# A change to a kernel

A Trainium2 kernel in Tile for eight cores. Each change is traced through the code before it is run; then its result is given, and at the end why.

## The inputs

From the reference program:

~~~python
D_MODEL = 1024
BATCH = 1
SEQ = 512
DEPTH = 2
N_MIXERS = 2
FOURIER_GROUPS = 4
FOURIER_GROUP_DIM = D_MODEL // FOURIER_GROUPS
RET_HEADS = 4
RET_QK_DIM = D_MODEL // RET_HEADS
RET_V_DIM = 2 * RET_QK_DIM
RET_CHUNK = 128
ROPE_BASE = 10000.0
D_FF = -(-8 * D_MODEL // (3 * 256)) * 256
EPS = 1e-6
kernel_name = "hybrid_fourier_retention_adaln_encoder"
_drawn_inputs = setup_float32
def setup_float32(seed: int = 0) -> dict:
    key = jax.random.key(0)
    ks = jax.random.split(key, 14)
    D, F = D_MODEL, D_FF
    n_four = len(range(0, DEPTH, N_MIXERS))
    n_ret = len(range(1, DEPTH, N_MIXERS))
    ret_in_w = 2 * RET_HEADS * RET_QK_DIM + 2 * RET_HEADS * RET_V_DIM
    ret_v_w = RET_HEADS * RET_V_DIM
    nrm = lambda k, shape, s: jax.random.normal(k, shape, jnp.float32) * s
    return {
        "x": nrm(ks[0], (BATCH, SEQ, D), 1.0),
        "c": nrm(ks[1], (BATCH, D), 1.0),
        "w_ada": nrm(ks[2], (DEPTH, D, 6 * D), 0.5 * D ** -0.5),
        "b_ada": nrm(ks[3], (DEPTH, 6 * D), 0.01),
        "norm_mix_g": 1.0 + nrm(ks[4], (DEPTH, D), 0.02),
        "norm_ffn_g": 1.0 + nrm(ks[5], (DEPTH, D), 0.02),
        "w_fourier_out": nrm(ks[6], (n_four, D, D), D ** -0.5),
        "w_ret_in": nrm(ks[7], (n_ret, D, ret_in_w), D ** -0.5),
        "w_ret_out": nrm(ks[8], (n_ret, ret_v_w, D), ret_v_w ** -0.5),
        "w_ffn_in": nrm(ks[9], (DEPTH, D, 2 * F), D ** -0.5),
        "w_ffn_out": nrm(ks[10], (DEPTH, F, D), F ** -0.5),
        "final_norm_g": 1.0 + nrm(ks[11], (D,), 0.02),
        "w_ada_final": nrm(ks[12], (D, 2 * D), 0.5 * D ** -0.5),
        "b_ada_final": nrm(ks[13], (2 * D,), 0.01),
    }
def setup_float32(seed=0):
    import zlib
    import numpy as np
    out = dict(_drawn_inputs(seed))
    spreads = {}
    factors = {'b_ada': 3.445,
     'norm_mix_g': 6.683,
     'norm_ffn_g': 6.915,
     'final_norm_g': 2.977,
     'b_ada_final': 4.284}
    for name, (base, spread) in spreads.items():
        noise = np.random.default_rng([zlib.crc32(name.encode()), seed]).standard_normal(out[name].shape)
        drawn = base * np.exp(spread * noise) if base else spread * noise
        out[name] = __import__('jax').numpy.asarray(drawn.astype(out[name].dtype))
    for name, factor in factors.items():
        out[name] = (out[name] * factor).astype(out[name].dtype)
    return out
def setup_inputs():
    return {k: jnp.asarray(v).astype(jnp.bfloat16) for k, v in setup_float32(0).items()}
~~~

## The kernel

This version passes the check below.

~~~python
from contextlib import ExitStack
import numpy as np
import ml_dtypes
import concourse.bass as bass
from concourse import mybir
from concourse.replica_groups import get_cc_xor_peer_info
BF = mybir.dt.bfloat16
F32 = mybir.dt.float32
I32 = mybir.dt.int32
ACT = mybir.ActivationFunctionType
ALU = mybir.AluOpType
GROUPS = [list(range(8))]
EPS = 1e-6
FT = [(0, 128), (128, 128), (256, 96)]
def input_shard_spec():
    all3 = ("core_a", "core_b", "hbm")
    return {
        "c": (None, all3),
        "x": (None, None, all3),
        "w_fourier_out": (None, ("core_a", "core_b"), None),
        "w_ada": (None, all3, None),
        "w_ada_final": (all3, None),
        "w_ffn_out": (None, all3, None),
        "w_ret_out": (None, ("core_a", "core_b"), None),
    }
def _tables():
    bf = ml_dtypes.bfloat16
    common = np.zeros((128, 128 + 2 * 514))
    common[:, 0:128] = np.eye(128)
    freq = np.concatenate([np.arange(0, 257, 2), np.arange(1, 256, 2)])
    th = 2 * np.pi * ((np.arange(256)[:, None] * freq[None, :]) % 512) / 512
    st = np.concatenate([np.cos(th), np.sin(th)], 1) / np.sqrt(512.0)
    common[:, 128:] = st.reshape(2, 128, 514).transpose(1, 0, 2).reshape(128, 1028)
    common = common.astype(bf)
    n = np.arange(256)
    ang = 2 * np.pi * ((n[:, None] * n[None, :]) % 256) / 256
    dft = np.stack([np.cos(ang), -np.sin(ang)], 0) / 16.0
    dft = dft.reshape(2, 2, 128, 2, 128).transpose(3, 2, 1, 0, 4).reshape(2, 128, 512).astype(bf)
    inv = 10000.0 ** (-np.arange(128) / 128.0)
    lgf = np.log1p(-np.exp2(-5.0 - np.arange(4)))
    lgb = lgf[::-1]
    mask = np.zeros((8, 128, 2, 4, 128))
    rope = np.zeros((8, 128, 2, 2, 128))
    j = np.arange(128)
    toks = lambda e, a: 64 * (j // 16) + 32 * a + 16 * e + j % 16
    for c in range(8):
        h, e = c // 2, c % 2
        for a in range(2):
            q = toks(e, a)
            for st, (sa, se) in enumerate([(0, e), (0, 1 - e), (1, e), (1, 1 - e)]):
                d = q[None, :] - toks(se, sa)[:, None]
                mask[c, :, a, st] = np.exp(np.abs(d) * np.where(d >= 0, lgf[h], lgb[h])) / 16.0
            rope[c, :, a, 0] = np.cos(q[None] * inv[:, None])
            rope[c, :, a, 1] = np.sin(q[None] * inv[:, None])
    rett = np.concatenate([mask.reshape(8, 128, 1024), rope.reshape(8, 128, 512)], 2).astype(bf)
    return common, dft, rett
def kernel(tc, ins, outs):
    nc = tc.nc
    out = outs[0]
    common_np, dft_np, ret_np = _tables()
    common_d = nc.inline_tensor(common_np, name="tab_common")
    dft_d = nc.inline_tensor(dft_np, name="tab_dft")
    ret_d = nc.inline_tensor(ret_np, name="tab_ret")
    with tc.sbuf_pool(name="sb", bufs=1) as sb, tc.sbuf_pool(name="xp", bufs=1) as xp, tc.sbuf_pool(
        name="wk", bufs=2
    ) as wk, tc.psum_pool(name="pm", bufs=5) as pmain, tc.psum_pool(name="pq", bufs=3) as psmall, ExitStack() as stack:
        T = lambda name, shape, dt=BF, tag=None: sb.tile(shape, dt, name=name, tag=tag or name)
        W = lambda name, shape, dt=BF, tag=None: wk.tile(shape, dt, name=name, tag=tag or name)
        PM = lambda shape, dt=F32: pmain.tile(shape, dt, name="psm", tag="m")
        PQ = lambda shape, dt=F32: psmall.tile(shape, dt, name="psq", tag="s")
        mm = nc.tensor.matmul
        V, A = nc.vector, nc.scalar
        def load(dst, src, on=None, eng=None):
            d = (eng or nc.sync).dma_start(out=dst, in_=src)
            if on is not None:
                after(d, on)
            return d
        def after(d, on):
            tc.add_manual_dep(
                d.ins, on.ins.name, mybir.DependencyInfo(mybir.DependencyClass.Sync, mybir.DependencyReason.DATA), reason="load order"
            )
        inflight = []
        def paced(dst, src, on):
            d = load(dst, src, on)
            n = 2 if 3 <= len(inflight) < 10 else 3
            if len(inflight) >= n:
                after(d, inflight[-n])
            inflight.append(d)
        ada = [T(f"ada{l}", [128, 6144]) for l in range(2)]
        ccol = T("ccol", [128, 1])
        A.preload_act_table_set("silu_and_others")
        xg = T("xg", [128, 4, 128])
        load(xg[:], ins["x"][0].rearrange("(a p) d -> p a d", p=128))
        load(ccol[:], ins["c"][0].rearrange("(p o) -> p o", o=1), eng=nc.scalar)
        for o in (0, 1024):
            load(ada[0][:, o : o + 1024], ins["w_ada"][0, :, o : o + 1024])
        vec1 = T("vec1", [64, 128])
        vec2 = T("vec2", [88, 128])
        ident_t = T("ident_t", [128, 128])
        ident = ident_t[:]
        load(vec1[0:48, :], ins["b_ada"][0].rearrange("(a p) -> a p", p=128), eng=nc.scalar)
        load(ident_t[:], common_d[:, 0:128], eng=nc.scalar)
        load(vec1[48:64, :], ins["norm_mix_g"].rearrange("l (a p) -> (l a) p", p=128), eng=nc.gpsimd)
        load(vec2[0:48, :], ins["b_ada"][1].rearrange("(a p) -> a p", p=128), eng=nc.gpsimd)
        load(vec2[48:64, :], ins["norm_ffn_g"].rearrange("l (a p) -> (l a) p", p=128), eng=nc.gpsimd)
        load(vec2[64:80, :], ins["b_ada_final"].rearrange("(a p) -> a p", p=128), eng=nc.gpsimd)
        load(vec2[80:88, :], ins["final_norm_g"].rearrange("(a p) -> a p", p=128), eng=nc.gpsimd)
        wfo = T("wfo", [128, 2, 1024])
        wfo_src = ins["w_fourier_out"][0].rearrange("(a p) d -> p a d", p=128)
        load(wfo[:, :, 0:512], wfo_src[:, :, 0:512])
        pid = nc.sync.partition_id()
        hd = pid // 2
        dft_t = T("dft_t", [128, 2, 2, 128])
        seqt = T("seqt", [128, 2, 514])
        wfi, wfx = [], []
        for l in range(2):
            wfi.append(T(f"wfi{l}", [128, 2, 8, 352], tag=("wfi0", "ada0")[l]))
            wfx.append(T(f"wfx{l}", [128, 3, 1024], tag=f"wfx{l}"))
        wadaf = T("wadaf", [128, 2048], tag="wfx0")
        wq = T("wq", [128, 8, 256])
        wkk = T("wkk", [128, 8, 256])
        wv = T("wv", [128, 8, 512])
        wg = T("wg", [128, 8, 512])
        wro = T("wro", [128, 4, 1024], tag="wfi0")
        rett = T("rett", [128, 1536])
        rsrc = ins["w_ret_in"][0].rearrange("(a p) f -> p a f", p=128)
        wsrc = ins["w_ret_out"][0].rearrange("(a p) d -> p a d", p=128)
        def load_ffn_in(l, t, on=None, k0=0, k1=8, load=load):
            src = ins["w_ffn_in"][l].rearrange("(a p) f -> p a f", p=128)
            load(wfi[l][:, t, k0:k1], src[:, k0:k1, bass.ds(pid * 352 + 2816 * t, 352)], on)
        def load_ffn_out(l, on=None, load=load):
            for m in range(2):
                load(wfx[l][:, m, :], ins["w_ffn_out"][l, 128 * m : 128 * m + 128, :], on)
            load(wfx[l][0:96, 2, :], ins["w_ffn_out"][l, 256:352, :], on)
        def load_wg(k, on):
            load(wg[:, k : k + 4], rsrc[:, k : k + 4, bass.ds(hd * 512 + 4096, 512)], on)
        def loads_after(stage, on):
            if stage == "ss":
                load(dft_t[:].rearrange("p k s i -> p (k s i)"), dft_d[bass.ds(pid % 2, 1)].rearrange("o p f -> (o p) f"), on)
                load(seqt[:], common_d[:, 128:1156].rearrange("p (k f) -> p k f", k=2))
                load(ada[0][:, 2048:3072], ins["w_ada"][0, :, 2048:3072])
                load(wfo[:, :, 512:1024], wfo_src[:, :, 512:1024])
            elif stage == "msa":
                load(ada[0][:, 3072:4096], ins["w_ada"][0, :, 3072:4096], on)
            elif stage == "msb":
                load(ada[0][:, 4096:5120], ins["w_ada"][0, :, 4096:5120], on)
                load_ffn_in(0, 0, on, 0, 4)
            elif stage == "oa":
                load(ada[0][:, 5120:6144], ins["w_ada"][0, :, 5120:6144], on)
            elif stage == "oa2":
                load_ffn_in(0, 0, on, 4, 8)
            elif stage == "ob":
                for k0, k1 in ((0, 2), (2, 5), (5, 8)):
                    load_ffn_in(0, 1, on, k0, k1)
            elif stage == "h0b":
                load_ffn_out(0, on)
                load(ada[1][:, 0:2048], ins["w_ada"][1, :, 0:2048], on)
            elif stage == "h0":
                for k in (0, 4):
                    load(wv[:, k : k + 4], rsrc[:, k : k + 4, bass.ds(hd * 512 + 2048, 512)], on)
            elif stage == "y0a":
                load(wkk[:], rsrc[:, :, bass.ds(hd * 256 + 1024, 256)], on)
                load(wq[:], rsrc[:, :, bass.ds(hd * 256, 256)], on)
                load_wg(0, on)
            elif stage == "hra":
                load(rett[:], ret_d[bass.ds(pid, 1)].rearrange("o p f -> (o p) f"), on)
            elif stage == "y0b":
                load_wg(4, on)
                for o in range(2048, 5120, 1024):
                    paced(ada[1][:, o : o + 1024], ins["w_ada"][1, :, o : o + 1024], on)
            elif stage == "hr":
                for k in range(4):
                    paced(wro[:, k], wsrc[:, k], on)
            elif stage == "kv":
                for k in (0, 4):
                    load_ffn_in(1, 0, on, k, k + 4, paced)
                paced(ada[1][:, 5120:6144], ins["w_ada"][1, :, 5120:6144], on)
                for o in (0, 1024):
                    paced(wadaf[:, o : o + 1024], ins["w_ada_final"][:, o : o + 1024], on)
                for k in (0, 4):
                    load_ffn_in(1, 1, on, k, k + 4, paced)
            elif stage == "rrb":
                load_ffn_out(1, on)
        warm_t = T("warm_t", [128, 512])
        V.memset(warm_t[:], 0.0)
        ones = T("ones", [128, 128])
        V.memset(ones[:], 1.0 / 1024.0)
        ones2 = T("ones2", [128, 128])
        V.memset(ones2[:], 1.0 / 512.0)
        epsc = T("epsc", [128, 1], F32)
        V.memset(epsc[:], EPS)
        X = lambda name, shape, dt=BF: xp.tile(shape, dt, name=name)
        ssx = X("ssx", [128, 8, 4], F32)
        xx = X("xx", [128, 8, 64])
        mra = [X("mra0", [128, 8, 2], F32), X("mra1", [128, 8, 16], F32)]
        mrg = [X(f"mrg{i}", [128, 8, 8], F32) for i in range(2)]
        mrs = X("mrs", [128, 8, 16], F32)
        mrb1 = X("mrb1", [128, 8, 24], F32)
        mrc1 = X("mrc1", [128, 8, 24], F32)
        hx = {n: [[X(f"{n}{a}{h}", [128, 8, 4, 32]) for h in range(2)] for a in range(2)] for n in ("h0_", "hr_", "hf_")}
        yx = {n: [[X(f"{n}{a}{h}", [128, 8, 128]) for h in range(2)] for a in range(2)] for n in ("ym_", "y0_", "y1_")}
        for n, a in (("ym_", 0), ("y1_", 1)):
            yx[n][a][1:] = [X(f"{n}{a}{h}", [128, 8, 64]) for h in (1, 2)]
        rr = [[X(f"rr{a}{h}", [128, 8, 64]) for h in range(2)] for a in range(2)]
        kp = [X(f"kp{a}", [128, 256]) for a in range(2)]
        vp = [X(f"vp{a}", [128, 512]) for a in range(2)]
        fx = [X(f"fin{a}", [128, 8, 256]) for a in range(2)]
        pairs = sum(hx.values(), []) + sum(yx.values(), []) + rr
        dsts = [ssx, xx] + mra + mrg + [mrs, mrb1, mrc1] + sum(pairs, []) + kp + vp + fx
        shared = [["h0_10", "h0_11"], ["hf_10", "hf_11"], ["fin0", "fin0b"], ["kp0", "vp0", "vp1", "kp1"]]
        names = [d.name for d in dsts] + [f.name + "b" for f in fx]
        group_of = {n: g for g in shared for n in g}
        first_of = {n: group_of[n][0] if n in group_of else n for n in names}
        firsts = sorted(set(first_of.values()), key=names.index)
        cc = stack.enter_context(tc.collective(replica_groups=GROUPS, shared_outs=[d[:] for d in dsts], sems=len(firsts)))
        sem_of = {n: cc.sems[firsts.index(first_of[n])] for n in names}
        sent = {}
        def arrives(key, inc, view):
            g = group_of.get(key, [key])
            sent[key] = (inc, view)
            if key == g[-1]:
                cc.wait_inc(sem_of[key], sum(sent[n][0] for n in g), acquire=[sent[n][1] for n in g])
        def exchange(dst, src, **pat):
            view, key = dst if isinstance(dst, tuple) else (dst[:], dst.name)
            arrives(key, cc.remote_dma_broadcast_einops(view, src[:], remote_sem=sem_of[key], **pat), view)
        def gather(dst, src):
            exchange(dst, src, repeat="R p f -> S p R f")
        def alltoall(dst, src):
            exchange(dst, src, rearrange="R P S F -> S P R F")
        def to_peer(dst, src):
            sem = sem_of[dst.name]
            for arm in tc.SwitchCoreId([mybir.EngineType.Pool], n=512):
                p = get_cc_xor_peer_info(arm.logical, 1, node_id_4=arm.node_id_4)
                cc.remote_dma(
                    dst[:], src[:], remote_sem=sem, pid=p.peer_pid, routing_id=p.peer_routing_id, dma_engine_mask=p.peer_dma_mask
                )
            arrives(dst.name, 16, dst[:])
        stack.enter_context(
            tc.manual_schedule(engines={mybir.EngineType.PE, mybir.EngineType.Activation, mybir.EngineType.DVE})
        )
        voff = (nc.vector.partition_id() % 2) * 16
        def warm(n):
            p = PM([128, 256])
            for _ in range(n):
                mm(p[:], lhsT=warm_t[:, 0:128], rhs=warm_t[:, 0:256], start=True, stop=True)
        def table_log():
            A.preload_act_table_set("natural_log_exp_and_others")
        def table_silu():
            A.preload_act_table_set("silu_and_others")
        def rsqrt(x, v, scale=1.0):
            A.activation(out=x[:], in_=v[:], func=ACT.Ln, scale=scale, bias=epsc[:, 0:1])
            A.activation(out=x[:], in_=x[:], func=ACT.Exp, scale=-0.5)
        warm(18)
        csil = T("csil", [128, 1])
        def partial_mods(n, parts):
            pr = PQ([128, n])
            cols = [w[:, o : o + 128] for w in parts for o in range(0, w.shape[1], 128)]
            for m, w in enumerate(cols):
                mm(pr[:, m : m + 1], lhsT=w, rhs=csil[:], start=True, stop=True)
            return pr
        def mods(recv, parts, bias):
            n = recv.shape[2]
            s = T("s_" + recv.name, [128, n], F32)
            i = V.tensor_add(out=s[:], in0=partial_mods(n, parts)[:], in1=bias)
            gather(recv, s)
            return i
        def mod_sum(dst, recv):
            return V.tensor_reduce(out=dst, in_=recv.rearrange("p r m -> p m r"), axis=mybir.AxisListType.X, op=ALU.add)
        ss = T("ss", [128, 4], F32)
        for t in range(4):
            if t < 2:
                junk = W("junk", [128, 128], tag="t1")
                A.activation(out=junk[:], in_=xg[:, t, :], func=ACT.Square, accum_out=ss[:, t : t + 1])
            else:
                junk = W("junkv", [128, 128], tag="sq")
                last = V.scalar_tensor_tensor(
                    out=junk[:], in0=xg[:, t, :], scalar=1.0, in1=xg[:, t, :], op0=ALU.mult, op1=ALU.mult, accum_out=ss[:, t : t + 1]
                )
        gather(ssx, ss)
        loads_after("ss", last)
        A.activation(out=csil[:], in_=ccol[:], func=ACT.Silu)
        table_log()
        pvec = PM([128, 64], BF)
        nc.tensor.transpose(pvec[:], vec1[:], ident[0:64, 0:64])
        pm0 = partial_mods(16, [ada[0][:, 0:2048]])
        px = PM([128, 512], BF)
        for t in range(4):
            nc.tensor.transpose(px[:, 128 * t : 128 * t + 128], xg[:, t, :], ident)
        xsend = T("xsend", [128, 8, 64])
        r = T("r", [128, 4], F32)
        mod_sum(r[:], ssx[:])
        negr = T("negr", [128, 4], F32)
        rsqrt(r, r, 1.0 / 1024.0)
        vt = T("vt", [128, 152], F32)
        vb = T("vb", [128, 152], F32)
        vt1, vt2 = vt[:, 0:128], vt[:, 128:152]
        def vectors(o, p):
            cols = slice(o, o + p.shape[1])
            V.tensor_copy(out=vt[:, cols], in_=p[:])
            V.tensor_scalar(out=vb[:, cols], in0=vt[:, cols], scalar1=0.125, scalar2=None, op0=ALU.mult)
        vectors(0, pvec)
        vbg = T("vbg", [128, 8], F32)
        V.scalar_tensor_tensor(out=vbg[:], in0=vb[:, 8:16], scalar=0.125, in1=vt1[:, 48:56], op0=ALU.add, op1=ALU.mult)
        s0 = T("s0", [128, 8, 2], F32)
        t0 = T("t0", [128, 8], F32)
        V.tensor_tensor(out=t0[:], in0=pm0[:, 8:16], in1=vt1[:, 48:56], op=ALU.mult)
        V.tensor_add(out=s0[:, :, 0], in0=pm0[:, 0:8], in1=vb[:, 0:8])
        last = V.tensor_add(out=s0[:, :, 1], in0=t0[:], in1=vbg[:])
        alltoall(mra[0], s0)
        loads_after("msa", last)
        V.tensor_scalar(out=negr[:], in0=r[:], scalar1=-1.0, scalar2=None, op0=ALU.mult)
        xs = T("xs", [128, 6, 128])
        for i, k in enumerate([0, 1, 2, 3, 2, 3]):
            f = (r if i < 4 else negr)[:, k : k + 1]
            if i in (0, 1, 2):
                A.activation(out=xs[:, i, :], in_=xg[:, k, :], func=ACT.Copy, scale=f)
            else:
                V.tensor_scalar(out=xs[:, i, :], in0=xg[:, k, :], scalar1=f, scalar2=None, op0=ALU.mult)
        fold = T("fold", [128, 2, 1024])
        def fold_mm(s, o):
            p = PM([128, 512])
            for k in range(2):
                mm(p[:], lhsT=dft_t[:, k, s, :], rhs=wfo[:, k, 512 * o : 512 * o + 512], start=(k == 0), stop=(k == 1))
            return fold[:, s, 512 * o : 512 * o + 512], p[:]
        for s in range(2):
            dst, src = fold_mm(s, 0)
            A.copy(out=dst, in_=src)
        A.copy(out=xsend[:].rearrange("p s t -> p (s t)"), in_=px[:])
        alltoall(xx, xsend)
        mod0 = T("mod0", [128, 48], F32)
        mod1 = T("mod1", [128, 48], F32)
        modf = T("modf", [128, 16], F32)
        def gs_of(name, sc, ng):
            g = T(name, [128, 8], F32)
            V.scalar_tensor_tensor(out=g[:], in0=sc, scalar=1.0, in1=ng, op0=ALU.add, op1=ALU.mult)
            return g
        ps = []
        for s in range(2):
            p = PM([128, 258])
            for par, (o, n) in enumerate([(0, 129), (129, 128)]):
                for k in range(4):
                    mm(
                        p[:, o : o + n], lhsT=xs[:, k + 2 * par * (k // 2), :], rhs=seqt[:, k % 2, 257 * s + o : 257 * s + o + n],
                        start=(k == 0), stop=(k == 3),
                    )
            ps.append(p)
            if s == 0:
                pm0 = partial_mods(8, [ada[0][:, 2048:3072]])
        shg = T("shg", [128, 4], F32)
        mod_sum(shg[:, 0:2], mra[0][:])
        V.tensor_scalar(out=shg[:, 2:3], in0=shg[:, 1:2], scalar1=-1.0, scalar2=None, op0=ALU.mult)
        sg0 = T("s_mrg0", [128, 8], F32)
        loads_after("msb", V.tensor_add(out=sg0[:], in0=pm0[:], in1=vb[:, 16:24]))
        gather(mrg[0], sg0)
        pvec = PQ([128, 88], BF)
        nc.tensor.transpose(pvec[:], vec2[:], ident[0:88, 0:88])
        folds = [fold_mm(s, 1) for s in range(2)]
        gm = T("gm", [128, 2, 512])
        part = lambda v, a: v.rearrange("p b (r a i) -> p b r a i", r=4, a=2)[:, :, :, a, :]
        direct = lambda s, a: part(ps[s][:, 0:258].rearrange("p (b i) -> p b i", b=2)[:, :, 0:128], a)
        mirror = lambda s, a: part(ps[s][:, 1:257].rearrange("p (b i) -> p b i", b=2)[:, :, ::-1], a)
        lower = lambda s, a: part(gm[:, s, 0:256].rearrange("p (i b) -> p b i", b=2), a)
        upper = lambda s, a: part(gm[:, s, 256:512].rearrange("p (i b) -> p b i", b=2), a)
        for a in range(2):
            V.tensor_scalar(out=lower(0, a), in0=direct(0, a), scalar1=shg[:, 1:2], scalar2=None, op0=ALU.mult)
            if a == 0:
                A.activation(out=lower(1, a), in_=direct(1, a), func=ACT.Copy, scale=shg[:, 1:2])
                V.scalar_tensor_tensor(
                    out=gm[:, 0, 0:1], in0=shg[:, 0:1], scalar=512.0**0.5, in1=gm[:, 0, 0:1], op0=ALU.mult, op1=ALU.add
                )
            V.tensor_scalar(out=upper(0, a), in0=mirror(0, a), scalar1=shg[:, 1:2], scalar2=None, op0=ALU.mult)
            if a == 0:
                A.activation(out=upper(1, a), in_=mirror(1, a), func=ACT.Copy, scale=shg[:, 2:3])
                for dst, src in folds:
                    A.copy(out=dst, in_=src)
            else:
                V.tensor_scalar(out=lower(1, a), in0=direct(1, a), scalar1=shg[:, 1:2], scalar2=None, op0=ALU.mult)
                V.tensor_scalar(out=upper(1, a), in0=mirror(1, a), scalar1=shg[:, 2:3], scalar2=None, op0=ALU.mult)
        mod_sum(mod0[:, 16:24], mrg[0][:])
        vectors(64, pvec)
        vbb = T("vbb", [128, 48], F32)
        identf = T("identf", [128, 128], F32)
        gmt = gm[:].rearrange("p s (r a t) -> p s r a t", r=8, a=2)
        def fourier_out(a, c0=0, c1=8):
            ends = (3, 5, 7) if a == 0 else (3, 7)
            for c in range(c0, c1):
                p = PM([128, 8, 32])
                for s in range(2):
                    mm(p[:], lhsT=fold[:, s, 128 * c : 128 * c + 128], rhs=gmt[:, s, :, a, :], start=(s == 0), stop=(s == 1))
                if c == 0 or c - 1 in ends:
                    c0, n = c, min(e for e in ends if e >= c) + 1 - c
                    ysend = W(f"ysend{n}", [128, 8, n, 32], tag="ysend" if n == 4 else "ysend2")
                if c % 2 == 0:
                    i = V.tensor_scalar(out=ysend[:, :, c - c0, :], in0=p[:], scalar1=mod0[:, 16 + c : 17 + c], scalar2=None, op0=ALU.mult)
                else:
                    i = A.activation(out=ysend[:, :, c - c0, :], in_=p[:], func=ACT.Copy, scale=mod0[:, 16 + c : 17 + c])
                if c in ends:
                    alltoall(yx["ym_"][a][ends.index(c)], ysend[:].rearrange("p s c t -> p s (c t)"))
            return i
        loads_after("oa", fourier_out(0))
        mods(mrs, [ada[0][:, 3072:5120]], vb[:, 24:40])
        loads_after("oa2", fourier_out(1, 0, 4))
        xr = [T("xr0", [128, 8, 32], F32), T("xr1", [128, 8, 32], F32)]
        bc = lambda v, n=8: v.unsqueeze(2).to_broadcast([128, n, 32])
        PC = [slice(0, 4), slice(4, 8)]
        class Norm:
            def __init__(self, a, gs, sh, name):
                self.a, self.gs, self.sh, self.name = a, gs, sh, name
                self.src = self.sq = self.t1 = None
            def begin(self, first=None):
                self.p = [PQ([128, 4, 32]) for _ in range(2)]
                self.src = self.p
                if first is not None:
                    for h in range(2):
                        mm(self.p[h][:], lhsT=ident, rhs=first[:, PC[h], 32 * self.a : 32 * self.a + 32], start=True, stop=False)
                    return
                flat = lambda t: t.rearrange("p c t -> p (c t)")
                for h in range(2):
                    mm(flat(self.p[h][:]), lhsT=identf[:], rhs=flat(xr[self.a][:, PC[h], :]), start=True, stop=False)
            def reduce(self, slots, h):
                p = PQ([128, 4, 32]) if self.src is None else self.p[h]
                parts = slots(p[:], h)
                for i, (dst, s) in enumerate(parts):
                    mm(dst, lhsT=ident, rhs=s, start=(i == 0 and self.src is None), stop=(i == len(parts) - 1))
                if self.src is None:
                    V.tensor_add(out=xr[self.a][:, PC[h], :], in0=p[:], in1=xr[self.a][:, PC[h], :])
            def piece(self, h):
                return xr[self.a][:, PC[h], :] if self.src is None else self.p[h][:]
            def reduce_dve(self, recv, h, first=None):
                t = W("ysum", [128, 128], F32, tag="t1")
                if recv[h].shape[2] == 64:
                    for e in range(2):
                        V.tensor_reduce(
                            out=t[:].rearrange("p (c e t) -> p e c t", c=4, e=2)[:, e], axis=mybir.AxisListType.X, op=ALU.add,
                            in_=recv[h][:].rearrange("p (i e) (c t) -> p e c t i", e=2, c=4)[:, e],
                        )
                else:
                    V.tensor_reduce(out=t[:], in_=recv[h][:].rearrange("p r f -> p f r"), axis=mybir.AxisListType.X, op=ALU.add)
                v = xr[self.a][:, PC[h], :]
                return V.tensor_add(out=v, in0=t[:].rearrange("p (c t) -> p c t", c=4), in1=v if first is None else first)
            def square(self, h):
                if self.sq is None:
                    self.sq = W("sq", [128, 11, 32])
                return A.activation(out=self.sq[:, PC[h], :], in_=self.piece(h), func=ACT.Square)
            def scale(self, h):
                if self.t1 is None:
                    self.t1 = W("t1", [128, 8, 32], F32)
                return V.tensor_tensor(out=self.t1[:, PC[h], :], in0=self.piece(h), in1=bc(self.gs[:, PC[h]], 4), op=ALU.mult)
            def mean(self, h):
                if h == 0:
                    self.pn = PQ([128, 32])
                for c in range(4 * h, 4 * h + 4):
                    mm(self.pn[:], lhsT=ones[:], rhs=self.sq[:, c, :], start=(c == 0), stop=(c == 7))
            def rstd(self):
                self.r = W("rstd", [128, 32], F32)
                rsqrt(self.r, self.pn)
            def keep(self):
                for h in range(2):
                    A.copy(out=xr[self.a][:, PC[h], :], in_=self.p[h][:])
            def times_r(self, h, src):
                n = src.shape[1] if h is None else 4
                sl = slice(0, 8) if h is None else PC[h]
                V.tensor_tensor(out=self.t1[:, sl, :], in0=src[:, sl, :], in1=self.r[:].unsqueeze(1).to_broadcast([128, n, 32]), op=ALU.mult)
            def send(self, dst, halves=(0, 1)):
                if 0 in halves:
                    self.h = W(self.name, [128, 8, 32])
                for h in halves:
                    self.times_r(h, self.t1)
                    i = V.tensor_tensor(out=self.h[:, PC[h], :], in0=self.t1[:, PC[h], :], in1=bc(self.sh[:, PC[h]], 4), op=ALU.add)
                    d = dst[h]
                    gather((d[:].rearrange("p r c t -> p r (c t)"), d.name), self.h[:, PC[h], :].rearrange("p c t -> p (c t)"))
                return i
            def square_out(self, h):
                self.square(h)
                if h == 0:
                    return A.activation(out=self.sq[:, 8:11, :], in_=self.piece(0)[:, 0:3, :], func=ACT.Square)
            def scale_out(self, h):
                if h == 0:
                    self.tb = W("fin", [128, 8, 32])
                V.tensor_tensor(
                    out=self.tb[:].rearrange("p (j q) t -> p q j t", j=2)[:, 2 * h : 2 * h + 2],
                    in0=self.piece(h).rearrange("p (q j) t -> p q j t", j=2),
                    in1=self.gs[:, PC[h]].rearrange("p (q j) -> p q j", j=2).unsqueeze(3).to_broadcast([128, 2, 2, 32]), op=ALU.mult,
                )
            def mean_out(self):
                pn = PQ([128, 1])
                for i in range(8):
                    mm(pn[:], lhsT=self.sq[:, i : i + 4, :].rearrange("p c t -> p (c t)"), rhs=ones[:, 0:1], start=(i == 0), stop=(i == 7))
                self.r = W("rout", [128, 1], F32)
                rsqrt(self.r, pn)
            def rows(self):
                self.pt = PQ([128, 2, 128], BF)
                for j in range(2):
                    nc.tensor.transpose(self.pt[:, j, :], self.tb[:, 4 * j : 4 * j + 4, :].rearrange("p q t -> p (q t)"), ident)
            def send_out(self):
                fsend = W("fsend", [128, 256])
                for h in range(2):
                    part = slice(64 * h, 64 * h + 64)
                    V.scalar_tensor_tensor(
                        out=fsend[part], in0=self.pt[part].rearrange("p j f -> p (j f)"), scalar=self.r[part, 0:1],
                        in1=shrows[part], op0=ALU.mult, op1=ALU.add,
                    )
                    gather((fx[self.a][part], fx[self.a].name + "b" * h), fsend[part])
        def slots_y(recv):
            def slots(p, h):
                if h == 0 or len(recv) == 2:
                    return [(p.rearrange("p c t -> p (c t)"), recv[h][:, r, :]) for r in range(8)]
                return [(p[:, 2 * i - 2 : 2 * i, :].rearrange("p c t -> p (c t)"), recv[i][:, r, :]) for i in (1, 2) for r in range(8)]
            return slots
        def slots_r(recv):
            return lambda p, h: [(p[:, :, 16 * e : 16 * e + 16], recv[h][:, 2 * i + e, :]) for e in range(2) for i in range(4)]
        gs_ffn0 = T("gs_ffn0", [128, 8], F32)
        nh0 = [Norm(a, gs_ffn0[:], mod0[:, 24:32], "hsend") for a in range(2)]
        n = nh0[0]
        n.begin(xx)
        ym = slots_y(yx["ym_"][0])
        for h in range(2):
            n.reduce(ym, h)
            n.square(h)
            if h == 0:
                mod_sum(mod0[:, 24:40], mrs[:])
                V.scalar_tensor_tensor(
                    out=gs_ffn0[:], in0=mod0[:, 32:40], scalar=1.0, in1=vt1[:, 112:120], op0=ALU.add, op1=ALU.mult
                )
            n.scale(h)
        for h in range(2):
            n.mean(h)
        n.rstd()
        n.send(hx["h0_"][0])
        n.keep()
        loads_after("ob", fourier_out(1, 4, 8))
        mods(mrg[1], [ada[0][:, 5120:6144]], vb[:, 40:48])
        warm(10)
        table_silu()
        def norm_b_sum(h):
            i = nh0[1].reduce_dve(yx["ym_"][1], h, xx[:, PC[h], 32:64])
            nh0[1].square(h)
            nh0[1].scale(h)
            return i
        def norm_b_rstd():
            for h in range(2):
                nh0[1].mean(h)
            nh0[1].rstd()
            table_silu()
        def late_vectors():
            mod_sum(mod0[:, 40:48], mrg[1][:])
            A.copy(out=identf[:], in_=ident)
            V.tensor_copy(out=vbb[:, 0:32], in_=vb[:, 80:112])
            V.tensor_copy(out=vbb[:, 32:48], in_=vb[:, 128:144])
        def ffn_half(l, a, hh, gate, evac, hooks):
            hook = lambda key: [f() for f in hooks.get(key, [])]
            act = W("act", [128, 3, 256])
            sg = W("sg", [128, 3, 256])
            tiles = {}
            def tile_in(t, m, halves):
                o, n = FT[m]
                if (t, m) not in tiles:
                    tiles[t, m] = PM([128, 256])
                p = tiles[t, m]
                for k in range(8):
                    if k // 4 in halves:
                        mm(p[0:n, :], lhsT=wfi[l][:, t, k, o : o + n], rhs=hh[k // 4][:, :, k % 4, :], start=(k == 0), stop=(k == 7))
                return p[0:n, :]
            if a == 0:
                for m in range(3):
                    tile_in(0, m, (0,))
            hook("H")
            for m, (o, n) in enumerate(FT):
                A.activation(out=sg[0:n, m, :], in_=tile_in(0, m, (1,) if a == 0 else (0, 1)), func=ACT.Silu)
                hook(f"G{m}")
            for m, (o, n) in enumerate(FT):
                V.tensor_tensor(out=act[0:n, m, :], in0=tile_in(1, m, (0, 1)), in1=sg[0:n, m, :], op=ALU.mult)
                hook(f"U{m}")
            pos = {}
            def tile_out(c, ms):
                if c not in pos:
                    pos[c] = PM([128, 256])
                for m in ms:
                    n = FT[m][1]
                    mm(pos[c][:], lhsT=wfx[l][0:n, m, 128 * c : 128 * c + 128], rhs=act[0:n, m, :], start=(m == 0), stop=(m == 2))
            halved = l == 1 and a == 1
            ends = (3, 5, 7) if halved else (3, 7)
            for c in range(3):
                tile_out(c, (0, 1))
            for c in range(8):
                if halved and c == 7:
                    for i in range(2):
                        p = PM([128, 128])
                        cols = slice(128 * i, 128 * i + 128)
                        for m in range(3):
                            n = FT[m][1]
                            mm(p[:], lhsT=wfx[l][0:n, m, 896:1024], rhs=act[0:n, m, cols], start=(m == 0), stop=(m == 2))
                        dst, src = ysend[:, 4 * i : 4 * i + 4, 1, :], p[:].rearrange("p (s t) -> p s t", s=4)
                        if i == 0:
                            last = A.activation(out=dst, in_=src, func=ACT.Copy, scale=gate[:, 7:8])
                        else:
                            last = V.tensor_scalar(out=dst, in0=src, scalar1=gate[:, 7:8], scalar2=None, op0=ALU.mult)
                    alltoall(yx["y1_"][1][2], ysend[:].rearrange("p s c t -> p s (c t)"))
                    continue
                tile_out(c, (2,) if c < 3 else (0, 1, 2))
                if c == 0 or c - 1 in ends:
                    c0, nc_ = c, min(e for e in ends if e >= c) + 1 - c
                    ysend = W(f"ysend{nc_}", [128, 8, nc_, 32], tag="ysend" if nc_ == 4 else "ysend2")
                src = pos[c][:].rearrange("p (s t) -> p s t", s=8)
                if evac[c] == "V":
                    last = V.tensor_scalar(out=ysend[:, :, c - c0, :], in0=src, scalar1=gate[:, c : c + 1], scalar2=None, op0=ALU.mult)
                else:
                    last = A.activation(out=ysend[:, :, c - c0, :], in_=src, func=ACT.Copy, scale=gate[:, c : c + 1])
                hook(f"O{c}")
                if c in ends:
                    alltoall(yx[("y0_", "y1_")[l]][a][ends.index(c)], ysend[:].rearrange("p s c t -> p s (c t)"))
            return last
        nr = [Norm(a, None, mod1[:, 0:8], "hsend") for a in range(2)]
        h0 = hx["h0_"]
        both = lambda f: [lambda: f(0), lambda: f(1)]
        hooks = {
            "H": [lambda: loads_after("h0b", norm_b_sum(0))],
            "G2": [lambda: norm_b_sum(1), table_log],
            "U0": [norm_b_rstd],
            "U2": [lambda: loads_after("h0", nh0[1].send(hx["h0_"][1])), late_vectors],
            "O6": [lambda: mods(mra[1], [ada[1][:, 0:2048]], vb[:, 64:80])],
        }
        last = ffn_half(0, 0, h0[0], mod0[:, 40:48], "VAVAVAVA", hooks)
        loads_after("y0a", last)
        def mix1():
            mod_sum(mod1[:, 0:16], mra[1][:])
            g = gs_of("gs_mix1", mod1[:, 8:16], vt1[:, 56:64])
            for n in nr:
                n.gs = g[:]
        hr = hx["hr_"]
        hq = [T(f"hq{a}", [128, 8, 128], tag=("hq0", "gm")[a]) for a in range(2)]
        def own_tokens(a):
            for h in range(2):
                V.tensor_copy(
                    out=hq[a][:, PC[h], :].rearrange("p c (r t) -> p c r t", r=8),
                    in_=hr[a][h][:, :, :, bass.ds(voff, 16)].rearrange("p r c t -> p c r t"),
                )
        y0a, y0b = yx["y0_"]
        hooks = {
            "G0": [lambda: nr[0].reduce_dve(y0a, 0)],
            "G1": [lambda: nr[0].reduce_dve(y0a, 1), mix1],
            "G2": [table_log, *both(nr[0].square), *both(nr[0].scale)],
            "U1": [*both(nr[0].mean), nr[0].rstd, lambda: nr[0].send(hr[0], (0,))],
            "U2": [lambda: loads_after("hra", nr[0].send(hr[0], (1,)))],
            "O4": [lambda: own_tokens(0)],
        }
        loads_after("y0b", ffn_half(0, 1, h0[1], mod0[:, 40:48], "VAVAVAVA", hooks))
        ko = [T(f"ko{a}", [128, 256]) for a in range(2)]
        qT = [T(f"qT{a}", [128, 2, 128]) for a in range(2)]
        vo = [T(f"vo{a}", [128, 512]) for a in range(2)]
        sgT = [T(f"sgT{a}", [128, 4, 128]) for a in range(2)]
        mask = rett[:, 0:1024].rearrange("p (a j t) -> p a j t", a=2, j=4)
        rope = rett[:, 1024:1536].rearrange("p (a s t) -> p a s t", a=2, s=2)
        def proj(a, w, fs=(0, 1), p=None):
            p = p or PM([128, 2, 128])
            for f in fs:
                for k in range(8):
                    mm(p[:, f, :], lhsT=w[:, k, 128 * f : 128 * f + 128], rhs=hq[a][:, k, :], start=(k == 0), stop=(k == 7))
            return p
        def rotate(a, p, dst):
            t1 = W("rt1", [128, 2, 128])
            t2 = W("rt2", [128, 2, 128])
            V.tensor_tensor(out=t1[:], in0=p[:], in1=rope[:, a, 0, :].unsqueeze(1).to_broadcast([128, 2, 128]), op=ALU.mult)
            V.tensor_tensor(out=t2[:], in0=p[:], in1=rope[:, a, 1, :].unsqueeze(1).to_broadcast([128, 2, 128]), op=ALU.mult)
            V.tensor_sub(out=dst[:, 0, :], in0=t1[:, 0, :], in1=t2[:, 1, :])
            return V.tensor_add(out=dst[:, 1, :], in0=t2[:, 0, :], in1=t1[:, 1, :])
        def rotate_k(a, p):
            i = rotate(a, p, ko[a][:].rearrange("p (f t) -> p f t", f=2))
            to_peer(kp[a], ko[a])
            return i
        pv = [None, None]
        def proj_v(a, k0, k1):
            if k0 == 0:
                pv[a] = PM([128, 512])
            for k in range(k0, k1):
                mm(pv[a][:], lhsT=hq[a][:, k, :], rhs=wv[:, k, :], start=(k == 0), stop=(k == 7))
        def store_v(a):
            junk = W("junkv", [128, 512], tag="rsend")
            nmean = W("nmean", [128, 2], F32)
            A.activation(out=junk[:], in_=pv[a][:], func=ACT.Copy, accum_out=nmean[:, 0:1])
            A.activation(out=nmean[:, 1:2], in_=nmean[:, 0:1], func=ACT.Copy, scale=-1.0 / 512.0)
            A.activation(out=vo[a][:], in_=pv[a][:], func=ACT.Identity, bias=nmean[:, 1:2])
            to_peer(vp[a], vo[a])
        def proj_g(a, d0, d1):
            p = PM([128, d1 - d0, 128])
            for d in range(d0, d1):
                for k in range(8):
                    mm(p[:, d - d0, :], lhsT=wg[:, k, 128 * d : 128 * d + 128], rhs=hq[a][:, k, :], start=(k == 0), stop=(k == 7))
            A.activation(out=sgT[a][:, d0:d1, :], in_=p[:], func=ACT.Silu)
        ksrc = [ko[0], kp[0], ko[1], kp[1]]
        vsrc = [vo[0], vp[0], vo[1], vp[1]]
        sc = [T(f"sc{a}", [128, 4, 128]) for a in range(2)]
        z = [T(f"z{a}", [128, 4, 128]) for a in range(2)]
        ysq = [T(f"ysq{a}", [128, 4, 128]) for a in range(2)]
        gr = [T(f"gr{a}", [128, 128], F32) for a in range(2)]
        def scores(a):
            p = PM([128, 4, 128])
            for st in range(4):
                for f in range(2):
                    mm(p[:, st, :], lhsT=ksrc[st][:, 128 * f : 128 * f + 128], rhs=qT[a][:, f, :], start=(f == 0), stop=(f == 1))
            V.tensor_tensor(out=sc[a][:], in0=p[:], in1=mask[:, a], op=ALU.mult)
        def attend(a, e):
            p = PM([128, 2, 128])
            for j in range(2):
                d = 2 * e + j
                for st in range(4):
                    mm(p[:, j, :], lhsT=vsrc[st][:, 128 * d : 128 * d + 128], rhs=sc[a][:, st, :], start=(st == 0), stop=(st == 3))
            return p
        def gated(a, e, p):
            if a * e == 1:
                V.tensor_tensor(out=z[a][:, 2 * e : 2 * e + 2, :], in0=p[:], in1=sgT[a][:, 2 * e : 2 * e + 2, :], op=ALU.mult)
            A.activation(out=ysq[a][:, 2 * e : 2 * e + 2, :], in_=p[:], func=ACT.Square)
            if a * e == 0:
                V.tensor_tensor(out=z[a][:, 2 * e : 2 * e + 2, :], in0=p[:], in1=sgT[a][:, 2 * e : 2 * e + 2, :], op=ALU.mult)
        def group_var(a):
            pvar = PQ([128, 128])
            for d in range(4):
                mm(pvar[:], lhsT=ones2[:], rhs=ysq[a][:, d, :], start=(d == 0), stop=(d == 3))
            rsqrt(gr[a], pvar)
        def ret_out(a, between):
            po = {}
            def tile_mm(c, ds=range(4)):
                if c not in po:
                    po[c] = PM([128, 2, 128])
                for j in range(2):
                    for d in ds:
                        o = 128 * (c + j)
                        mm(po[c][:, j, :], lhsT=wro[:, d, o : o + 128], rhs=z[a][:, d, :], start=(j == 0 and d == 0), stop=(j == 1 and d == 3))
            for c in range(0, 8, 2):
                if c > 2:
                    tile_mm(c)
                if c == 0:
                    for ds in ((0, 1), (2, 3)):
                        tile_mm(0, ds)
                        tile_mm(2, ds)
                    between()
                if c % 4 == 0:
                    rsend = W("rsend", [128, 8, 4, 16])
                for j in range(2):
                    i = V.scalar_tensor_tensor(
                        out=rsend[:, :, c % 4 + j, :], in0=po[c][:, j, :].rearrange("p (s t) -> p s t", s=8), scalar=mod1[:, 16 + c + j : 17 + c + j],
                        in1=gr[a][:].rearrange("p (s t) -> p s t", s=8), op0=ALU.mult, op1=ALU.mult,
                    )
                if c % 4 == 2:
                    alltoall(rr[a][c // 4], rsend[:].rearrange("p s c t -> p s (c t)"))
            return i
        pk = proj(0, wkk)
        pq = proj(0, wq)
        nr[1].reduce_dve(y0b, 0)
        nr[1].square(0)
        nr[1].reduce(slots_y(y0b), 1)
        nr[1].square(1)
        nr[1].scale(0)
        nr[1].scale(1)
        rotate_k(0, pk)
        proj_v(0, 0, 6)
        for h in range(2):
            nr[1].mean(h)
        proj_v(0, 6, 8)
        nr[1].rstd()
        loads_after("hr", nr[1].send(hr[1]))
        rotate(0, pq, qT[0])
        table_silu()
        store_v(0)
        proj_g(0, 0, 4)
        mods(mrb1, [ada[1][:, 2048:5120]], vbb[:, 0:24])
        own_tokens(1)
        proj_v(1, 0, 8)
        store_v(1)
        loads_after("kv", rotate_k(1, proj(1, wkk)))
        rotate(1, proj(1, wq), qT[1])
        proj_g(1, 0, 4)
        table_log()
        scores(0)
        mod_sum(mod1[:, 16:40], mrb1[:])
        nf = [Norm(a, None, mod1[:, 24:32], "hsend") for a in range(2)]
        nf[0].begin()
        for e in range(2):
            gated(0, e, attend(0, e))
        group_var(0)
        ret_out(0, lambda: None)
        gs_ffn1 = gs_of("gs_ffn1", mod1[:, 32:40], vt1[:, 120:128])
        for n in nf:
            n.gs = gs_ffn1[:]
        scores(1)
        mods(mrc1, [ada[1][:, 5120:6144], wadaf[:]], vbb[:, 24:48])
        gated(1, 0, attend(1, 0))
        r0 = slots_r(rr[0])
        for h in range(2):
            nf[0].reduce(r0, h)
            nf[0].square(h)
            nf[0].scale(h)
        p = attend(1, 1)
        for h in range(2):
            nf[0].mean(h)
        nf[0].rstd()
        gated(1, 1, p)
        mod_sum(mod1[:, 40:48], mrc1[:, :, 0:8])
        nf[0].send(hx["hf_"][0])
        shb = T("shb", [128, 2, 2, 4, 32])
        rest = T("sh_rest", [128, 8], F32)
        spread = lambda v: v.rearrange("p (q j) -> p j q", j=2).unsqueeze(3).to_broadcast([128, 2, 4, 32])
        shrows = T("shrows", [128, 256], F32)
        gs_fin = T("gs_fin", [128, 8], F32)
        def last_mods():
            mod_sum(modf[:], mrc1[:, :, 8:24])
            V.scalar_tensor_tensor(out=gs_fin[:], in0=modf[:, 8:16], scalar=1.0, in1=vt2[:, 16:24], op0=ALU.add, op1=ALU.mult)
            V.tensor_copy(out=shb[:, 0], in_=spread(modf[:, 0:8]))
            V.tensor_sub(out=rest[:].rearrange("p (q j) -> p j q", j=2), in0=modf[:, 0:8].rearrange("p (q j) -> p j q", j=2), in1=shb[:, 0, :, :, 0])
            V.tensor_copy(out=shb[:, 1], in_=spread(rest[:]))
        def between():
            group_var(1)
            nf[0].keep()
            table_silu()
        loads_after("rrb", ret_out(1, between))
        last_mods()
        def shift_rows():
            ps = PQ([128, 2, 128])
            for j in range(2):
                for i in range(2):
                    mm(ps[:, j, :], lhsT=shb[:, i, j].rearrange("p q t -> p (q t)"), rhs=ident, start=(i == 0), stop=(i == 1))
            A.copy(out=shrows[:], in_=ps[:].rearrange("p j f -> p (j f)"))
        fin = [Norm(a, gs_fin[:], modf[:, 0:8], "fin") for a in range(2)]
        hf = hx["hf_"]
        hooks = {
            "G2": [*both(lambda h: nf[1].reduce_dve(rr[1], h)), *both(nf[1].square), table_log, *both(nf[1].scale)],
            "U1": [*both(nf[1].mean), nf[1].rstd, table_silu],
            "U2": [lambda: nf[1].send(hf[1])],
        }
        ffn_half(1, 0, hf[0], mod1[:, 40:48], "VAVAVAVA", hooks)
        dst_rows = out[0].rearrange("(r a t) (q f) -> a q t r f", r=8, a=2, t=32, q=4)
        def store_rows(a, h):
            for q in (2 * h, 2 * h + 1):
                eng = nc.sync if a == 0 or q % 2 == 0 else nc.scalar
                load(dst_rows[a, q], fx[a][32 * q : 32 * q + 32, :, :], last if a == 0 else None, eng)
        hooks = {
            "G0": [shift_rows],
            "G2": [table_log, *both(lambda h: fin[0].reduce_dve(yx["y1_"][0], h))],
            "U0": [*both(fin[0].square_out), *both(fin[0].scale_out)],
            "U1": [fin[0].rows, fin[0].mean_out],
            "U2": [fin[0].send_out],
        }
        last = ffn_half(1, 1, hf[1], mod1[:, 40:48], "AAAAAVAV", hooks)
        fin[1].begin()
        warm(3)
        y1b = slots_y(yx["y1_"][1])
        for h in range(2):
            fin[1].reduce(y1b, h)
            fin[1].square_out(h)
            fin[1].scale_out(h)
        fin[1].mean_out()
        fin[1].rows()
        fin[1].send_out()
        for a in range(2):
            for h in range(2):
                store_rows(a, h)
~~~

## The check

Each version is built for the chip and then run in the instruction-level simulator with its race detector on. The run must end, and the outputs must be finite and agree with the reference within bounds. A version can fail by a data race, a semaphore race, a deadlock, NaN or inf, wrong values, a read of memory that it has not written, or a refusal by the build. The simulator fills memory that was never written with NaN and refuses most reads of bytes that still belong to an earlier tile. Tile gives a tile its slot at its first write; tiles of one tag take their slots in the order in which the code first writes them, while other ready work may be reordered; a deadlock over slots is found when the kernel is built. The race detector takes semaphore waits and drains, with what follows from them, as order. Queue order serves between TensorE's matmuls and transposes, except in the row-tile case below; on another engine it does not order a compute instruction's write after an earlier compute instruction's read, whatever the distance. It also counts as data races, when nothing orders them, two engines on one PSUM bank and 32-partition quadrant, reads included; two matmuls from different row tiles of one tiling mode into one bank and quadrant; and two Pool instructions in which different Q7 cores both read or both write the same 16 partitions, the cores being counted from each operand's start partition. A wait on an engine's compute instruction covers its earlier compute instructions. Most reads of SBUF or PSUM bytes last written under another tensor's name are refused, padding included.

## Change 1, to the kernel above

~~~diff
--- before.py
+++ after.py
@@ -82,7 +82,7 @@
         inflight = []
         def paced(dst, src, on):
             d = load(dst, src, on)
-            n = 2 if 3 <= len(inflight) < 10 else 3
+            n = 2 if 3 <= len(inflight) < 11 else 3
             if len(inflight) >= n:
                 after(d, inflight[-n])
             inflight.append(d)
@@ -123,6 +123,7 @@
         wg = T("wg", [128, 8, 512])
         wro = T("wro", [128, 4, 1024], tag="wfi0")
         rett = T("rett", [128, 1536])
+        rett_src = ret_d[bass.ds(pid, 1)].rearrange("o p f -> (o p) f")
         rsrc = ins["w_ret_in"][0].rearrange("(a p) f -> p a f", p=128)
         wsrc = ins["w_ret_out"][0].rearrange("(a p) d -> p a d", p=128)
         def load_ffn_in(l, t, on=None, k0=0, k1=8, load=load):
@@ -133,7 +134,7 @@
                 load(wfx[l][:, m, :], ins["w_ffn_out"][l, 128 * m : 128 * m + 128, :], on)
             load(wfx[l][0:96, 2, :], ins["w_ffn_out"][l, 256:352, :], on)
         def load_wg(k, on):
-            load(wg[:, k : k + 4], rsrc[:, k : k + 4, bass.ds(hd * 512 + 4096, 512)], on)
+            load(wg[:, k : k + 2], rsrc[:, k : k + 2, bass.ds(hd * 512 + 4096, 512)], on)
         def loads_after(stage, on):
             if stage == "ss":
                 load(dft_t[:].rearrange("p k s i -> p (k s i)"), dft_d[bass.ds(pid % 2, 1)].rearrange("o p f -> (o p) f"), on)
@@ -149,26 +150,29 @@
                 load(ada[0][:, 5120:6144], ins["w_ada"][0, :, 5120:6144], on)
             elif stage == "oa2":
                 load_ffn_in(0, 0, on, 4, 8)
+                load_ffn_in(0, 1, on, 0, 2)
             elif stage == "ob":
-                for k0, k1 in ((0, 2), (2, 5), (5, 8)):
+                for k0, k1 in ((2, 5), (5, 8)):
                     load_ffn_in(0, 1, on, k0, k1)
             elif stage == "h0b":
                 load_ffn_out(0, on)
                 load(ada[1][:, 0:2048], ins["w_ada"][1, :, 0:2048], on)
             elif stage == "h0":
+                load(wkk[:], rsrc[:, :, bass.ds(hd * 256 + 1024, 256)], on)
+            elif stage == "y0a":
+                load(wq[:], rsrc[:, :, bass.ds(hd * 256, 256)], on)
                 for k in (0, 4):
                     load(wv[:, k : k + 4], rsrc[:, k : k + 4, bass.ds(hd * 512 + 2048, 512)], on)
-            elif stage == "y0a":
-                load(wkk[:], rsrc[:, :, bass.ds(hd * 256 + 1024, 256)], on)
-                load(wq[:], rsrc[:, :, bass.ds(hd * 256, 256)], on)
+            elif stage == "hra":
+                load(rett[:, 1024:1536], rett_src[:, 1024:1536], on)
                 load_wg(0, on)
-            elif stage == "hra":
-                load(rett[:], ret_d[bass.ds(pid, 1)].rearrange("o p f -> (o p) f"), on)
             elif stage == "y0b":
-                load_wg(4, on)
+                for k in (2, 4, 6):
+                    load_wg(k, on)
                 for o in range(2048, 5120, 1024):
                     paced(ada[1][:, o : o + 1024], ins["w_ada"][1, :, o : o + 1024], on)
             elif stage == "hr":
+                paced(rett[:, 0:1024], rett_src[:, 0:1024], on)
                 for k in range(4):
                     paced(wro[:, k], wsrc[:, k], on)
             elif stage == "kv":
@@ -617,7 +621,9 @@
             "H": [lambda: loads_after("h0b", norm_b_sum(0))],
             "G2": [lambda: norm_b_sum(1), table_log],
             "U0": [norm_b_rstd],
-            "U2": [lambda: loads_after("h0", nh0[1].send(hx["h0_"][1])), late_vectors],
+            "U1": [lambda: nh0[1].send(hx["h0_"][1], (0,))],
+            "U2": [lambda: loads_after("h0", nh0[1].send(hx["h0_"][1], (1,)))],
+            "O4": [late_vectors],
             "O6": [lambda: mods(mra[1], [ada[1][:, 0:2048]], vb[:, 64:80])],
         }
         last = ffn_half(0, 0, h0[0], mod0[:, 40:48], "VAVAVAVA", hooks)
~~~

### Trace

**Step 1. The hunks, in order.**
- `paced`: the window bound goes from 10 to 11, so it touches only manual dependencies among DMAs.
- `rett_src`: a named view of `ret_d`, row `pid`.
- `load_wg`: each call now fills two of the eight `wg` k-rows instead of four.
- `loads_after`: `wfi[0]` t=1 rows 0:2 move to "oa2". `wkk` moves to "h0". `wq` then `wv` go under "y0a". `rett[:, 1024:1536]` and `load_wg(0)` go under "hra". `load_wg` 2, 4, 6 go under "y0b". `rett[:, 0:1024]` becomes the first paced load under "hr".
- Hooks of `ffn_half(0, 0, ...)`: the send of `h0_1` is split over "U1" and "U2", and `late_vectors` moves from "U2" to "O4".

**Step 2. The paced window.** The old sequence was 3 (`ada[1]`), 4 (`wro`), 2, 1, 2, 2, which is 14 loads. The new one has `rett` as index 3, so 15. For index 0, `len` is 0, n is 3 and no dependency is added. For index 3, n is 2 and the load waits on `inflight[1]`. For index 10, n is 2 and it waits on index 8. For index 11, n is 3 and it waits on index 8. Index 14 waits on index 11. Every edge points to a lower index, so the pacing edges form no cycle. The bound of 11 shifts with the inserted element.

**Step 3. Is all of `wg` still loaded?** The calls are k = 0 ("hra") and 2, 4, 6 ("y0b"), giving rows 0:2, 2:4, 4:6, 6:8. `proj_g` reads `wg[:, k, ...]` for k in 0..7, first in `proj_g(0, 0, 4)`, after `ffn_half(0, 1, ...)`. Both stages are issued within or right after that half. All eight rows are written under the name `wg` before the read in code order, and Tile derives the semaphore. That closes on the loop `for k in (2, 4, 6)`.

**Step 4. Is all of `rett` loaded before it is read?** Columns 1024:1536 (`rope`) load at "hra", in hook "U2" of `ffn_half(0, 1, ...)`. The first reader is `rotate(0, ...)`, called through `rotate_k(0, pk)` after that half. Columns 0:1024 (`mask`) load at "hr", after `nr[1].send(hr[1])`. Their first reader is `scores(0)`, later in the code. The two column sets add up to 1536, and each write precedes its read.

**Step 5. Do the other moved loads still precede their readers?** `wfi[0]` t=1 rows 0:2 come from "oa2", 2:5 and 5:8 from "ob"; these total eight, and the first use is `tile_in(1, m, (0, 1))` in `ffn_half(0, 0, ...)`, after both. `wkk` is issued at "h0", `wq` and `wv` at "y0a"; their readers `proj(0, wkk)`, `proj(0, wq)` and `proj_v` come after the second half. Each of the three has its own tag, so no slot is handed over. `wro` still takes the `wfi0` slot, and the `rett` load ahead of it depends on `hr`, not on `wro`. No slot cycle appears.

**Step 6. Does the split send keep the buffers and the shared semaphore right?** `send(dst, (0,))` sets `self.h` because `0 in halves`; `send(dst, (1,))` reuses it. `self.r` is produced by `norm_b_rstd` in "U0", ahead of "U1", and both halves of `self.t1` are scaled in "H" and "G2". `h0_10` and `h0_11` are one group: `arrives` records the first increment and calls `cc.wait_inc` at the second key, with the sum and both views. The order of the keys is unchanged, and `ffn_half(0, 1, ...)` reads these buffers later. `send` still returns the last VectorE instruction for "h0". This part holds.

**Step 7. What does `late_vectors` write, and who reads it first?** It runs `mod_sum(mod0[:, 40:48], mrg[1][:])`, `A.copy(out=identf[:], in_=ident)`, and two copies into `vbb`. `identf` is first read in `begin()` without `first`, that is `nf[0].begin()`, much later. `vbb` is first read at `mods(mrb1, ..., vbb[:, 0:24])`, also later. Those two close.

**Step 8. Is `mod0[:, 40:48]` written before it is used?** The call is `ffn_half(0, 0, h0[0], mod0[:, 40:48], "VAVAVAVA", hooks)`, so `gate` is exactly those columns. Earlier writes to `mod0` are `mod0[:, 16:24]` from `mrg[0]` and `mod0[:, 24:40]` from `mrs`. No other line writes columns 40:48.

The output loop, by hand:
- c = 0: `evac[0]` is "V", so `V.tensor_scalar(..., scalar1=gate[:, 0:1])` reads `mod0[:, 40:41]`. Then `hook("O0")`, which is empty.
- c = 1: `A.activation(..., scale=gate[:, 1:2])` reads column 41.
- c = 2 and c = 3 read columns 42 and 43, and at c = 3 `alltoall(yx["y0_"][0][0], ...)` sends that piece.
- c = 4: `scalar1=gate[:, 4:5]` reads column 44, and only afterwards does `hook("O4")` run `late_vectors`.
- c = 5 to 7 read columns written by then.

In the earlier order "U2" fired before the loop, so all eight columns were ready. Now five columns are read before their only write.

**Step 9. Can scheduling bring the write forward?** PE, Activation and DVE are under `tc.manual_schedule`, so the VectorE stream keeps code order: the c = 0 evacuation stands ahead of the `mod_sum` on the same engine. Dependencies are tracked from the traced order too, so the later `mod_sum` becomes a write after those reads, not a producer for them. ScalarE's reads at c = 1 and 3 have no producer to wait on either.

**Step 10. What do the reads return?** `mod0` has its own tag in `sb` with `bufs=1`, and its slot was taken at the write of columns 16:24. Columns 40:48 hold no earlier tile's data by any printed line, so they are bytes never written, which the simulator fills with NaN. The c = 0 product would be NaN and be sent to every core in `y0_00`, then into `xr[0]`. The root event is the read of unwritten memory; NaN in the outputs would be its consequence.

**Step 11. Weighing.** The load moves, pacing, split send and `rett` split all close. The moved `late_vectors` does not: the gate columns for c = 0 to 4 are read before `mod_sum` writes them, on every core and every schedule. The forecast is a failure by a read of never-written memory, with NaN spreading as the nearest alternative label.

Verdict before the run: it reads memory that it has not written, or goes out of bounds (chance of passing: 3 in 100).

### Result

The version read memory that it had not written, or went out of bounds.

~~~text
concourse.bass_interp.WorkerFailure: Worker process crashed during simulation: 1 (exit code 1), 3 (exit code 1), 4 (exit code 1), 5 (exit code 1), 6 (exit code 1), 7 (exit code 1), 8 (exit code 1)
Worker 1 raised RuntimeError: Attempt to read data for sbuf tensor mod0_308 (id: 92) accessed memory that's uninitialized
(The other workers' errors are in this exception's `raised`, and on stderr.)
~~~

## Trying a fix

Step 8 found this. The message's `mod0_308` is `mod0`, reported by worker 1 on SBUF; the unwritten columns are 40:48, passed as `gate` and read from c = 0, before `hook("O4")`. Only the `mod_sum` must return to "U2"; the three copies can stay at "O4".

~~~diff
--- before.py
+++ after.py
@@ -547,6 +547,7 @@
             nh0[1].rstd()
             table_silu()
+        def gate_sum():
+            mod_sum(mod0[:, 40:48], mrg[1][:])
         def late_vectors():
-            mod_sum(mod0[:, 40:48], mrg[1][:])
             A.copy(out=identf[:], in_=ident)
             V.tensor_copy(out=vbb[:, 0:32], in_=vb[:, 80:112])
@@ -623,5 +624,5 @@
             "U0": [norm_b_rstd],
             "U1": [lambda: nh0[1].send(hx["h0_"][1], (0,))],
-            "U2": [lambda: loads_after("h0", nh0[1].send(hx["h0_"][1], (1,)))],
+            "U2": [lambda: loads_after("h0", nh0[1].send(hx["h0_"][1], (1,))), gate_sum],
             "O4": [late_vectors],
             "O6": [lambda: mods(mra[1], [ada[1][:, 0:2048]], vb[:, 64:80])],
~~~

`gate_sum` writes all eight gate columns after the "U2" send and before the c = 0 evacuation, the order of the passing kernel. `identf` and `vbb` are still written well before their first readers. No tile, tag or send is added. The remaining risk is a fault in the regrouped loads or the split send that the early stop hid; both traced clean. Chance of passing: 91 in 100.

The patched version passed the check.

The pass confirms that the early gate read was the fault. It supports the load moves, pacing and split send only together, since no hunk was tested alone, and the patched version was not run on a chip. The patch cures the fault and adds no more order than the reads need. It gives up one part of the change: the sum into the gate columns is no longer put off to "O4".

## Why change 1 failed

The rule is that a dependency follows traced order: a read traced ahead of the only write of its bytes has no producer, and the check refuses most reads of memory never written, these gate reads included. Before the change, "U2" ran the sum ahead of the output loop.

A chip would be harmed too (not run): the gate would multiply whatever those SBUF bytes held, and the wrong pieces would be sent to all cores.

The trace in hindsight. The forecast was right. Step 8 decided it, with step 7 listing what `late_vectors` writes and step 9 fixing the order on the manually scheduled engines.

The first run settles that the read is refused as uninitialized before NaN can reach an output, the alternative left open in steps 10 and 11. The patched version, which keeps the load moves, the pacing and the split send and leaves the three copies at "O4", supports the closings of steps 2 to 7. No step rested on left-out lines.

To carry over. When a helper that bundles several writes moves to a later hook, list every tensor slice it writes and find the first reader of each, including slices passed in under another name such as `gate`. Check that the hook fires before that first read, counting the reads of earlier loop trips as well as one in the same trip.
